# A change to a kernel

A Trainium2 kernel in Tile. Each change is traced through the code before it is run; then its result is given, and at the end why.

## The inputs

From the reference program:

~~~python
D_MODEL = 1024
BATCH = 1
SEQ = 512
DEPTH = 2
CHUNK = 64
N_MIXERS = 2
N_MAMBA = (DEPTH + 1) // 2
N_RWKV = DEPTH // 2
N_VRES = max(N_RWKV - 1, 0)
D_FF = 2816
FFN_HALF = 0.5
NORM_EPS = 1e-6
N_NORMS = 6
M_EXPAND = 2
M_D_INNER = M_EXPAND * D_MODEL
M_HEADDIM = 64
M_HEADS = M_D_INNER // M_HEADDIM
M_GROUPS = 8
M_HPG = M_HEADS // M_GROUPS
M_D_STATE = 128
M_D_CONV = 4
M_CONV_DIM = M_D_INNER + 2 * M_GROUPS * M_D_STATE
M_D_IN_PROJ = M_D_INNER + M_CONV_DIM + M_HEADS
M_DT_MIN = 0.001
M_DT_MAX = 0.1
M_NORM_EPS = 1e-5
R_HEAD = 64
R_HEADS = D_MODEL // R_HEAD
R_DECAY_LORA = 64
R_AAA_LORA = 64
R_MV_LORA = 32
R_GATE_LORA = 128
R_N_SHIFT = 6
R_LNX_EPS = 64e-5
R_L2_EPS = 1e-12
kernel_name = "hybrid_mamba2_rwkv7_macaron_sandwich"
_first_inputs = setup_inputs
_narrow_inputs = setup_inputs
~~~

The reference program's inputs, by name, type and shape:

~~~text
x: float32 [1, 512, 1024]
norms: float32 [2, 6, 1024]
ffn_w_in: float32 [2, 2, 1024, 5632]
ffn_w_out: float32 [2, 2, 2816, 1024]
m_in_proj: float32 [1, 1024, 6176]
m_conv_w: float32 [1, 4, 4096]
m_conv_b: float32 [1, 4096]
m_dt_bias: float32 [1, 32]
m_A_log: float32 [1, 32]
m_D: float32 [1, 32]
m_norm_w: float32 [1, 2048]
m_out_proj: float32 [1, 2048, 1024]
r_mix: float32 [1, 6, 1024]
r_w_rkv: float32 [1, 3, 1024, 1024]
r_w_o: float32 [1, 1024, 1024]
r_w0: float32 [1, 1024]
r_w1: float32 [1, 1024, 64]
r_w2: float32 [1, 64, 1024]
r_a0: float32 [1, 1024]
r_a1: float32 [1, 1024, 64]
r_a2: float32 [1, 64, 1024]
r_v0: float32 [0, 1024]
r_v1: float32 [0, 1024, 32]
r_v2: float32 [0, 32, 1024]
r_g1: float32 [1, 1024, 128]
r_g2: float32 [1, 128, 1024]
r_k_k: float32 [1, 1024]
r_k_a: float32 [1, 1024]
r_r_k: float32 [1, 16, 64]
r_lnx_w: float32 [1, 1024]
r_lnx_b: float32 [1, 1024]
~~~

## The kernel

This version passes the check below. Parts that the changes do not touch are left out, as marked.

~~~python
from contextlib import ExitStack
from itertools import chain
import numpy as np
import concourse.bass as bass
import concourse.bacc as bacc
import concourse.tile as tile
from concourse import mybir
from concourse.bass_utils import run_bass_kernel_spmd
F32 = mybir.dt.float32
F32R = mybir.dt.float32r
I32 = mybir.dt.int32
AF = mybir.ActivationFunctionType
ALU = mybir.AluOpType
ORDERED = {mybir.EngineType.Activation, mybir.EngineType.DVE, mybir.EngineType.Pool}
PSUM = bass.MemoryType.PSUM
DRAM = bass.MemoryType.DRAM
P = 128
T = 512
HT = 256
HALF = (slice(0, 256), slice(256, 512))
SLAB = 1024
D = 1024
KD = D // P
DFF = 2816
KF = DFF // P
EPS = 1e-6
# ... lines 27 to 49 left out
NP = 8
SQ = 8
S0 = "ttxxx"
S1 = "xxt"
SEQ = "s00ezN1x11NN10x110nxN00n0111222tt22NNx02x"
FIRST = "KlGlVltioHHtGGKziiGzK"
UNIT = "aagagahakkgaahtgkazvtaaoza"
UNIT_F = "afkkaghakgafgfhfafgfaavoafzttaaza"
DECAY = float(np.exp(-0.5))
REPS = 64e-5
def step(g, n=1):
# ... lines 61 to 68 stand in the diff
        self.pos = 0
        self.lo_eng = nc.vector
# ... lines 71 to 77 stand in the diff
    def _raw(self, i):
        ap = self.aps[i]
        n = ap.shape[-1]
# ... lines 81 to 107 stand in the diff
            made = i, self._parts(i, *t, self.nc.vector)
            yield
        self._send(*made)
        yield
    def _send(self, i, parts):
        for z, d in zip(parts, self.kept[i]):
            self.nc.sync.dma_start(d, z.bitcast(F32))
    def pause_after(self, n):
# ... lines 116 to 128 stand in the diff
        i = self.pos
        self.pos += 1
        self.prefetch(i)
        return self.parts[i]
class Stage:
    TAIL = 4
    def __init__(self, t, gi, scale):
# ... lines 136 to 152 stand in the diff
    def early(self, hf):
        return iter(())
# ... lines 155 to 164 stand in the diff
        for hf in range(2):
            for k in range(KD):
                self.pre_x(hf, k)
            self.ready(hf)
            for _ in self.head(hf):
                pass
    def add(self, hf, k, z):
        h = self.t.h[k][:, HALF[hf]]
        self.t.tt(h, h, z, ALU.add, self.nc.gpsimd if k % 2 else self.nc.vector)
    def body(self, nxt):
        raise NotImplementedError
class Trunk:
    def __init__(self, ctx, tc, ins, out, plan=("ffn0", "mamba", "ffn1", "ffn2", "rwkv", "ffn3")):
        nc = self.nc = tc.nc
        self.tc, self.ins = tc, ins
        self.const = ctx.enter_context(tc.tile_pool(name="const", bufs=1))
# ... lines 181 to 197 stand in the diff
        self.cst = self.const.tile([P, C_END], F32, tag="cst", name="cst")
        nc.scalar.dma_start(self.vec[:, :V_CW], ins["vec"][:, :V_CW])
        for hf in range(2):
            self.stream.load_ahead(hf + 1)
            for k in range(KD):
                nc.sync.dma_start(self.h[k][:, HALF[hf]], x[:, k, HALF[hf]])
        self.stream.load_ahead(4)
        nc.sync.dma_start(self.cst, ins["cst"])
        nc.sync.dma_start(self.vec[:, V_CW:], ins["vec"][:, V_CW:])
        self.ident = self.cst[:, C_ID:C_ID + P]
        self.ones = self.cst[:, C_ONE:C_ONE + P]
        self.tri = self.cst[:, C_TRI:C_TRI + P]
        self.fill = iter(())
        self.new_rs()
        first = stages[0]
        first.start()
        for i, st in enumerate(stages):
            st.body(stages[i + 1] if i + 1 < len(stages) else Output(self, out))
    def slot(self, name, dtype=F32):
        return self.slots.tile([P, T], dtype, tag="s", name=name)
    def bank(self, name):
        return self.ps.tile([P, T], F32, tag="ps", name=name)
    def mm(self, out, lhsT, rhs, start, stop=True):
        self.nc.tensor.matmul(out, lhsT, rhs, start=start, stop=stop, skip_group_check=True)
    def mm3(self, out, w, x, start, stop):
        self.mm(out, w[0], x[0], start, False)
        self.mm(out, w[0], x[1], False, False)
        self.mm(out, w[1], x[0], False, stop)
    def parts(self, t):
        hh, hl = self.slot("hh", F32R), self.slot("hl", F32R)
        self.nc.scalar.copy(hh, t)
        self.nc.vector.tensor_tensor(out=hl, in0=t, in1=hh.bitcast(F32), op=ALU.subtract)
        return hh, hl
    def tt(self, out, a, b, op, eng=None):
        (eng or self.nc.vector).tensor_tensor(out=out, in0=a, in1=b, op=op)
    def stt(self, out, a, s, b, op0, op1):
        self.nc.vector.scalar_tensor_tensor(out=out, in0=a, scalar=s, in1=b, op0=op0, op1=op1)
    def rsqrt(self, y, x):
        for _ in self.rsqrt_steps(y, x):
            step(self.fill)
# ... lines 238 to 244 stand in the diff
        self.tt(t, g, g, ALU.mult)
        self.stt(t, t, -3.562951, x, ALU.mult, ALU.mult)
        self.stt(g, t, 1.50227, g, ALU.add, ALU.mult)
        yield
        self.tt(t, g, g, ALU.mult)
        self.stt(t, t, 64.0 / 9.0, x, ALU.mult, ALU.mult)
        yield
        self.stt(t, t, -10.0 / 3.0, t, ALU.add, ALU.mult)
        self.stt(y, t, 5.0, g, ALU.add, ALU.mult)
        yield
    def new_rs(self):
        self.rs_bank = self.bank("rs_bank")
    def row_sums(self, ssq, nb, acc=None):
        acc = self.rs_bank if acc is None else acc
        for b in range(nb):
# ... lines 260 to 269 stand in the diff
    def row_spread(self, r, nb, rb=None):
        rb = self.rs_bank[:, HT:] if rb is None else rb
        for b in range(nb):
            self.mm(rb[:, b * P:(b + 1) * P], r[:, b:b + 1].broadcast_to([P, P]), self.ident, start=(b == 0))
        return rb
    def squares(self, hf, step, eng=None):
        res = []
        for k in range(KD):
            s2, h = self.slot("sq")[:, :HT], self.h[k][:, HALF[hf]]
            if k % 2 and not eng:
                self.tt(s2, h, h, ALU.mult)
            else:
                self.nc.scalar.square(s2, h)
            if k % step:
                self.tt(res[-1], res[-1], s2, ALU.add, eng or (self.nc.vector if hf else self.nc.gpsimd))
# ... lines 285 to 291 stand in the diff
        deep = tail == 8 < nk
        whole = wide or not (side or deep)
        place, pairs, banks = {}, {}, []
        def by_tile(ms):
            for m in ms:
                b = self.bank(f"acc{m}")
                banks.append(b)
                for hf in range(2):
                    place[hf, m] = b[:, HALF[hf]]
        def by_half(hf, mps):
            for mp in mps:
                b = pairs[hf, mp] = self.bank(f"acc{hf}{mp}")
                for j in range(2):
                    place[hf, 2 * mp + j] = b[:, HALF[j]]
        if whole:
            by_tile(range(2 * len(mps)))
        else:
            for hf in range(1 if side else 2):
                by_half(hf, mps)
        one_half = bool(side) and not wide
        side = side or iter(())
        def cols(m, k):
            c = (k % 2 * 4 + m % 4 if wide else m) * P
            return slice(c, c + P)
        def mm(hf, m, k, w, x):
            c = cols(m, k)
            self.mm3(place[hf, m], [a[:, c] for a in w], [a[:, HALF[hf]] for a in x],
                     k == 0 and (hf, m // 2) in pairs and m % 2 == 0, k == nk - 1)
        def mm_all(m, k, w, x):
            c = cols(m, k)
            self.mm3(banks[m], [a[:, c] for a in w], x, k == 0, k == nk - 1)
        slab = lambda k: self.stream.get() if k % 2 == 0 or not wide else ws[-1]
        ws, xs = [], []
        order = ExitStack()
        if wide:
            order.enter_context(self.tc.manual_schedule(engines=ORDERED))
        for k in range(nk):
            if deep and k == nk - tail:
                self.stream.pause_after(tail)
            if not deep or k < nk - tail:
                ws.append(slab(k))
            xs.append(get(k))
            if k < nk - tail:
                for m in range(2 * len(mps)):
                    if whole:
                        mm_all(m, k, ws[-1], xs[-1])
                    else:
# ... lines 339 to 344 stand in the diff
                    step(side)
        for _ in side:
            pass
        order.close()
        def products(hf, ms):
            for m in ms:
                for k in range(nk - tail, nk):
                    mm(hf, m, k, ws[k], xs[k])
        def across(hf, mps, ks=range(0 if wide else nk - tail, nk)):
            for k in ks:
                if k == len(ws):
                    ws.append(slab(k))
                for mp in mps:
                    for m in (2 * mp, 2 * mp + 1):
                        mm(hf, m, k, ws[k], xs[k])
        tg, sqs = [[], []], [None, None]
        def square(sq, hf, m):
            nc.scalar.square(sq[:, HALF[m % 2]], place[hf, m])
        def squared(hf, mp, sq=None):
            if sq is None:
# ... lines 365 to 371 left out
            if mp:
                self.tt(sq, sqs[hf], sq, ALU.add, eng)
            if mp == 3:
                self.tt(sq[:, HALF[0]], sq[:, HALF[0]], sq[:, HALF[1]], ALU.add)
# ... lines 376 to 379 left out
        def scale_tile(hf, m):
            if m % 2 == 0:
                tg[hf].append(self.slot("tg"))
            g = self.vec[:, gi * 8 + m:gi * 8 + m + 1]
            nc.vector.tensor_scalar(out=tg[hf][m // 2][:, HALF[m % 2]], in0=place[hf, m], scalar1=g, scalar2=None,
                                    op0=ALU.mult)
        def evac(hf, mp):
            squared(hf, mp)
            scaled(hf, mp)
# ... lines 389 to 395 stand in the diff
                v = tg[hf][mp].rearrange("p (j t) -> p j t", j=2)
                self.tt(v, v, rb.unsqueeze(1).broadcast_to([P, 2, HT]), ALU.mult)
            times(0)
            if last:
                times(1)
            yield
            for mp in range(4):
                for k in (2 * mp, 2 * mp + 1):
                    nxt.add(hf, k, tg[hf][mp][:, HALF[k % 2]])
                if mp < 3 - last:
                    times(mp + 1 + last)
                for k in (2 * mp, 2 * mp + 1):
                    nxt.pre_x(hf, k)
                yield
            yield from nxt.early(hf)
        def run(ops):
            for i in ops:
# ... lines 413 to 416 left out
                elif i in "012":
                    nxt.pair(int(i))
                elif i in "st":
                    self.stream.lo_eng = nc.vector if i == "s" else nc.gpsimd
                    self.stream.parts_ahead(len(self.stream.parts) - self.stream.pos + 1)
                    self.stream.lo_eng = nc.vector
                else:
                    if i == "N":
                        self.fill = xa
                    step({"x": xa, "y": xb, "q": pb}.get(i, nb))
                    self.fill = iter(())
        with self.tc.manual_schedule(engines=ORDERED):
            if wide:
# ... lines 430 to 435 left out
                self.stream.pause_after(nk // 2)
# ... lines 437 to 441 left out
                for i in range(4):
                    across(1, (2,), range(i * nk // 4, (i + 1) * nk // 4))
# ... lines 444 to 447 left out
                self.stream.parts_ahead(4)
                evac(1, 3)
            else:
                if one_half:
                    by_half(1, mps)
                for mp in range(4):
                    if deep and mp % 2 == 0:
                        across(0, (mp, mp + 1))
                    elif tail < min(nk, 8):
# ... lines 457 to 473 left out
                for mp in range(4):
                    if deep:
                        for i in range(2):
                            ks = nk - tail + 4 * i
# ... lines 478 to 483 left out
                        if mp == 2:
                            self.stream.resume()
                            self.stream.hold = True
                            xa, xb, pb, nb = nxt.mixing(0), nxt.mixing(1), nxt.products(), norm(1)
# ... lines 488 to 492 left out
            self.stream.hold = True
            if deep:
                with self.tc.manual_schedule(engines=ORDERED | {mybir.EngineType.PE}):
                    run(SEQ)
                    for i in range((nxt.HEAD + nxt.MORE) // 2):
                        while nxt.done[i] < KD:
                            nxt.pair(i)
                    for _ in chain(xa, nb, xb, pb):
                        pass
            else:
                ha, nb = nxt.head(0), norm(1)
                step(na)
                nxt.ready(0)
                step(ha, 2)
                step(nb)
                step(ha, 2)
                step(nb)
                for _ in range(5):
                    step(ha)
                    step(nb)
                rows = next(iter(nxt.rows), iter(()))
                step(rows)
                self.stream.prefetch(self.stream.pos)
                nxt.ready(1)
                hb = nxt.head(1)
                step(hb, 5)
                step(rows)
                for _ in hb:
                    pass
            if not deep:
                self.stream.hold = False
                self.stream.prefetch()
    def proj(self, outs, x, t0, n, m=P, step=P, first=True, side=None):
        for k in range(KD):
            for o, w, c in outs:
                self.mm3(o, [a[:, c + k * step: c + k * step + m] for a in w], [a[:, t0:t0 + n] for a in x[k]],
                         first and k == 0, k == KD - 1)
            if side and k in (3, 7):
                next(side, None)
class Output(Stage):
    def __init__(self, t, out):
        self.t, self.nc, self.rows = t, t.nc, []
        self.o = out.rearrange("p (k t) -> p k t", k=KD)
    def add(self, hf, k, z):
        self.t.tt(z, z, self.t.h[k][:, HALF[hf]], ALU.add, self.nc.gpsimd if k % 2 else self.nc.vector)
        (self.nc.scalar if hf and k % 2 == 0 else self.nc.sync).dma_start(self.o[:, k, HALF[hf]], z)
    def pre_x(self, hf, k):
        pass
    def ready(self, hf):
        pass
    def head(self, hf):
# ... lines 544 to 552 stand in the diff
            self.hw = [t.stream.get() for _ in range(2 * self.HEAD)]
            self.hb, self.hid = [], {}
        banks = [t.bank("head") for _ in range(self.HEAD)]
        self.hb.append(banks)
        for k in range(KD):
            for j in range(self.HEAD):
                for i in range(2):
                    ms = slice(k * P, (k + 1) * P)
                    t.mm3(banks[j][:, HALF[i]], [a[:, ms] for a in self.hw[2 * j + i]],
                          [a[:, HALF[hf]] for a in self.x[k]], k == 0 and i == 0, k == KD - 1)
            yield
    def start(self):
        t = self.t
        t.stream.hold = True
        self.hb, self.hid, self.hw = [[t.bank("head") for _ in range(self.HEAD)] for _ in HALF], {}, []
        def tile(hf, m):
            for k in range(KD):
                t.mm3(self.hb[hf][m // 2][:, HALF[m % 2]], [a[:, k * P:(k + 1) * P] for a in self.hw[m]],
                      [a[:, HALF[hf]] for a in self.x[k]], k == 0 and m % 2 == 0, k == KD - 1)
        for hf in range(2):
            for k in range(KD):
                self.pre_x(hf, k)
                if hf == 0 and k in (1, 7):
                    self.hw.append(t.stream.get())
            for m in range(2):
                tile(hf, m)
        for m in range(2, 2 * self.HEAD):
            self.hw.append(t.stream.get())
            for hf in range(2):
                tile(hf, m)
        self.ready(0)
        self.ready(1)
        t.stream.hold = False
# ... lines 586 to 600 stand in the diff
                self.gate(j, HALF[hf], HT, [b[:, HALF[0]], b[:, HALF[1]]])
        def between():
            step(self.rows[1])
            yield
            gates(0)
            yield
            yield
            step(self.rows[1])
            gates(1)
# ... lines 610 to 630 stand in the diff
        return [ins["mdt"]] + [ins["min"][j] for j in range(48)] + [ins["mout"][j] for j in range(16)]
    def head(self, hf):
        t = self.t
        if hf == 0:
            self.hw = [t.stream.get() for _ in range(4)]
            self.dtb, self.xb, self.hb = t.bank("dt"), t.bank("x0"), []
        b = t.bank("head")
        self.hb.append(b)
        for k in range(KD):
            x = [a[:, HALF[hf]] for a in self.x[k]]
            t.mm3(self.dtb[:MH, HALF[hf]], [a[:, k * MH:(k + 1) * MH] for a in self.hw[0]], x,
                  k == 0 and hf == 0, k == KD - 1)
            for i in range(2):
                t.mm3(b[:, HALF[i]], [a[:, k * P:(k + 1) * P] for a in self.hw[1 + i]], x,
                      k == 0 and i == 0, k == KD - 1)
            t.mm3(self.xb[:, HALF[hf]], [a[:, k * P:(k + 1) * P] for a in self.hw[3]], x,
                  k == 0 and hf == 0, k == KD - 1)
            yield
    def softplus(self, out, x, n):
        t, nc = self.t, self.nc
        sm = lambda nm: t.small.tile([P, P], F32, tag="sp_" + nm, name=nm, bufs=1)[:, :n]
        e, s, q, p = sm("e"), sm("s"), sm("q"), sm("p")
        t.stt(e, x, -1.0, x, ALU.mult, ALU.max)
        nc.scalar.activation(e, e, AF.Exp, scale=-1.0)
        nc.vector.tensor_scalar(out=s, in0=e, scalar1=2.0, scalar2=None, op0=ALU.add)
# ... lines 656 to 659 left out
        for d in (15, 13, 11, 9, 7, 5, 3):
            t.stt(p, p, 1.0 / d, q, ALU.add, ALU.mult)
        t.stt(p, p, 1.0, s, ALU.add, ALU.mult)
        nc.vector.tensor_scalar(out=e, in0=x, scalar1=0.0, scalar2=None, op0=ALU.max)
        t.stt(out, p, 2.0, e, ALU.mult, ALU.add)
    def body(self, nxt):
        t, nc = self.t, self.nc
        vec, rs = t.vec, self.rs
        sm = lambda nm: t.small.tile([P, P], F32, tag="m_" + nm, name=nm, bufs=1)
        rows_d = t.dram.tile([2, MH, T], F32, tag="mrows", name="mrows")
        yn_d = t.dram.tile([2 * MG, P, T], F32, tag="myn", name="myn")
# ... lines 671 to 673 left out
        def conv(raws):
            a = [t.slot("conv") for _ in raws]
            w = lambda ti, j: vec[:, V_CW + ti * 4 + j: V_CW + ti * 4 + j + 1]
            for z, (raw, ti) in zip(a, raws):
                nc.scalar.activation(z, raw, AF.Identity, scale=w(ti, 3), bias=vec[:, V_CB + ti: V_CB + ti + 1])
            yield
            for z, (raw, ti) in zip(a, raws):
                for s in (1, 2, 3):
                    t.stt(z[:, s:], raw[:, :T - s], w(ti, 3 - s), z[:, s:], ALU.mult, ALU.add)
            yield
            for z in a:
                nc.scalar.activation(z, z, AF.Silu)
            yield a
        def scaled(bank):
            r = t.slot("raw")
            t.tt(r, bank, rs, ALU.mult)
            return r
        def start():
            yield
            step(self.rows[1])
            yield
            nc.scalar.activation(ea[:, :MH], vec[:, V_AL:V_AL + MH], AF.Exp)
            step(self.rows[1])
            dtr = t.slot("dtr")[:MH]
            t.tt(dtr, self.dtb[:MH], rs[:MH], ALU.mult)
            nc.vector.tensor_scalar(out=dtr, in0=dtr, scalar1=vec[:MH, V_DT:V_DT + 1], scalar2=None, op0=ALU.add)
            raw0 = [t.slot("raw") for _ in range(2)]
            for i in range(2):
                for hf in range(2):
                    t.tt(raw0[i][:, HALF[hf]], self.hb[hf][:, HALF[i]], rs[:, HALF[hf]], ALU.mult)
# ... lines 704 to 711 left out
            t.stt(c4(da), c4(dt), -1.0, ea[:, :MH].unsqueeze(1).broadcast_to([P, 4, MH]), ALU.mult, ALU.mult)
# ... lines 713 to 727 left out
            t.tt(ee, pa[:, P:2 * P], acum, ALU.subtract)
            nc.scalar.activation(ee, ee, AF.Exp)
            nc.scalar.activation(eend, pa[:, P:2 * P], AF.Exp)
            load(0)
# ... lines 732 to 736 left out
            xf = next(xc)
            for z in zs:
                nc.scalar.activation(z, z, AF.Silu)
            yield bcf + xf + zs
        rows, erows = {}, {}
        def load(g):
            rows[g], erows[g] = [], []
            for h in range(4 * g, 4 * g + 4):
                for i, lst in ((0, rows), (1, erows)):
                    lst[g].append(t.slot("row"))
                    nc.sync.dma_start(lst[g][-1], rows_d[i, h:h + 1, :].broadcast_to([P, T]))
        def ssd(g, Bf, Cf, x0, x1, z0, z1):
            heads = range(4 * g, 4 * g + 4)
            hs = slice(4 * g, 4 * g + 4)
            rw, er = rows.pop(g), erows.pop(g)
# ... lines 752 to 755 left out
            for c in range(4):
                cs = slice(c * P, (c + 1) * P)
                t.mm(pcb[:, cs], Bf[:, cs], Cf[:, cs], c == 0)
            bt, cb = t.slot("bt"), t.slot("cb")
            nc.scalar.copy(bt, pb)
# ... lines 761 to 763 left out
            for cp in range(2):
                px = t.bank("xT")
                for c in range(2):
                    for q, xf in enumerate((x0, x1)):
                        nc.tensor.transpose(px[:, (2 * c + q) * P:(2 * c + q + 1) * P],
                                            xf[:, (2 * cp + c) * P:(2 * cp + c + 1) * P], t.ident)
# ... lines 770 to 776 left out
            for hl, h in enumerate(heads):
                r = rw[hl]
                for c in range(4):
                    nc.vector.tensor_scalar(out=r[:, c * P:(c + 1) * P], in0=r[:, c * P:(c + 1) * P],
                                            scalar1=acum3[:, c, h:h + 1], scalar2=0.0, op0=ALU.subtract, op1=ALU.min)
                nc.scalar.activation(r, r, AF.Exp)
            for r, e in zip(rw, er):
# ... lines 784 to 787 left out
            for c in range(3):
# ... lines 789 to 791 left out
                if c == 0:
                    nc.scalar.copy(s, pst[:, :256])
                else:
                    v = lambda z: z.rearrange("p (h d) -> p h d", h=4)
                    t.tt(v(s), v(st[-1]), eend3[:, c, hs].unsqueeze(2).broadcast_to([P, 4, 64]), ALU.mult)
                    t.tt(s, s, pst[:, :256], ALU.add)
# ... lines 798 to 800 left out
            for q, (xf, zf) in enumerate(((x0, z0), (x1, z1))):
                py = t.bank("y")
                for c in range(4):
                    for part in range(2):
                        if part and not c:
                            continue
# ... lines 807 to 815 left out
                t.stt(y, xf, vec[:, V_D + 2 * g + q: V_D + 2 * g + q + 1], py, ALU.mult, ALU.add)
                t.tt(y, y, zf, ALU.mult, nc.gpsimd)
                s2 = t.slot("sq")
                nc.scalar.square(s2, y)
                ys.append(y)
                sqs.append(s2)
            if g + 1 < MG:
                load(g + 1)
            t.tt(sqs[0], sqs[0], sqs[1], ALU.add, nc.gpsimd)
# ... lines 825 to 827 left out
            r = t.row_rstd(4, 1.0 / 256, MEPS, ga)
            yield
            rb = t.row_spread(r, 4, t.bank("g_rb"))
            for q in range(2):
                nw = vec[:, V_NW + 2 * g + q: V_NW + 2 * g + q + 1]
                t.stt(ys[q], ys[q], nw, rb, ALU.mult, ALU.mult)
                nc.sync.dma_start(yn_d[2 * g + q], ys[q])
            yield
        def project(side=None):
# ... lines 837 to 840 left out
        def ahead(loads, parts):
# ... lines 842 to 847 left out
        order = ExitStack()
        order.enter_context(t.tc.manual_schedule(engines=ORDERED))
        t.stream.lo_eng = nc.gpsimd
        first = start()
        next(first)
        last = project(first)
        o = project(first)
        for _ in range(2):
            first.send(last)
            last, o = o, project()
# ... lines 858 to 885 left out
        def get(k):
            ahead(k + 5, k + 3)
            return yp[k]
# ... lines 889 to 895 left out
class Rwkv(Stage):
    HEAD = 4
    MORE = 2
    TAIL = 8
    def slabs(self):
# ... lines 901 to 908 left out
    def early(self, hf):
# ... lines 910 to 922 left out
    def mix(self, i, sl, xs, head=False):
        t, nc, prev = self.t, self.nc, None
        a, b = max(sl.start, 1), sl.stop
        def split(k, m, x):
# ... lines 927 to 948 left out
    def mixing(self, hf):
        t = self.t
        sl = HALF[hf]
# ... lines 952 to 974 left out
    def keys(self, hf, k, i=None):
        t, sl = self.t, HALF[hf]
# ... lines 977 to 981 left out
    def body(self, nxt):
        t, nc = self.t, self.nc
        vec = t.vec
# ... lines 985 to 1019 left out
        t.stream.split_ahead = 3
        t.stream.pause_after(27 - len(self.pk))
        def col_sums(acc, j, sq, np=NP):
            n = sq.shape[1]
            t.mm(acc[:2 * np, :n], sel[:, 16 * j:16 * j + 2 * np], sq, j == 0, j == np - 1)
        def zeros():
            rs = t.slot("rh", F32R), t.slot("rl", F32R)
# ... lines 1027 to 1052 left out
        def low_weights():
# ... lines 1054 to 1056 left out
            for z in (self.om, vec[:, V_MIX:V_MIX + 48]):
                m = z.rearrange("p (i k) -> p k i", k=KD)[:, :, 1::3]
                parts = []
# ... lines 1060 to 1076 left out
        order = ExitStack()
        order.enter_context(t.tc.manual_schedule(engines=ORDERED))
        t.stream.hold = True
# ... lines 1080 to 1094 left out
        hid = t.slot("lh")
# ... lines 1096 to 1101 left out
        t.stream.hold = False
        t.stream.prefetch()
        step(ka, 3)
        for _ in mx:
# ... lines 1106 to 1134 left out
        def decay(i):
            sg, al, e, _ = st[i]
# ... lines 1137 to 1140 left out
        def operands(i):
            en, al, e, rows = st.pop(i)
            k = ks.pop(i)
            ar = t.stream.split.tile([P, SLAB], F32, tag="whi", name="ars")
            bk = t.stream.split.tile([P, SLAB], F32, tag="wlo", name="bks")
            kr, m = t.slot("kr"), t.slot("m")
            nc.scalar.activation(m, al, AF.Identity, scale=hka[:, i:i + 1], bias=ka1[:, i:i + 1])
            nc.scalar.activation(al, al, AF.Identity, scale=-0.5, bias=half[:, 0:1])
            t.stt(kr, k, nkk[:, i:i + 1], rows, ALU.mult, ALU.mult)
            t.tt(m, m, k, ALU.mult, nc.gpsimd)
            t.tt(far(bk), qs(m), qs(en), ALU.mult, nc.gpsimd)
            a4, k4, e4 = near(ar), qs(kr), qs(e)
            t.tt(a4[:, :, :, 1:], k4[:, :, :, 1:], e4[:, :, :, :63], ALU.mult)
            nc.scalar.copy(a4[:, :, :, 0:1], k4[:, :, :, 0:1])
            b5 = abd[i % 2].rearrange("p (q s h t) -> p q s h t", q=4, s=2, h=2)
            for h in range(2):
                hp = slice(h * 64, h * 64 + 64)
                nc.scalar.copy(b5[hp, :, :, h, :], a4[hp])
            t.tt(al, al, kr, ALU.mult)
            t.tt(near(bk), qs(al), qs(en), ALU.mult)
            nc.scalar.copy(epc[:, i, :], c8(e)[:, :, 63])
            st[i] = ar, bk, e
# ... lines 1163 to 1174 left out
        def keep(i, pm):
            gs = t.slot("gs")
            nc.scalar.copy(gs, pm)
            nc.sync.dma_start(gd[:, :, i, :], gs.rearrange("p (c t) -> p c t", c=4))
        def invert():
            tm = [t.stream.raw.tile([P, 32, 32], F32, tag="raw", name="tm") for _ in range(2)]
# ... lines 1181 to 1191 left out
            for s in range(1, 31):
                n = 31 - s
                for b in range(2):
                    t3 = tp[:, b, :s * n].rearrange("p (r t) -> p r t", r=s)
# ... lines 1196 to 1207 left out
        def buffers(gq):
            z2 = [t.stream.split.tile([P, SLAB], F32, tag=tag, name="arb") if gq else
                  t.stream.raw.tile([P, SLAB], F32, tag="raw", name="arb") for tag in ("whi", "wlo")]
# ... lines 1211 to 1217 left out
        units = {}
        part = lambda z, il: z[il // 2][:, (il % 2) * 256:(il % 2 + 1) * 256]
        def load(cq, gq):
            un = units[cq, gq] = {"ar": [], "bk": []}
            for j in range(2):
                for nm, src in (("ar", ard), ("bk", bkd)):
                    z = t.slot(nm)
                    nc.sync.dma_start(z.rearrange("p (i x) -> p i x", i=2), src[cq, gq, :, 2 * j:2 * j + 2, :])
                    un[nm].append(z)
            for il in range(4):
                for h in range(2):
                    hp = slice(64 * h, 64 * h + 64)
                    nc.sync.dma_start(arb[gq][il][hp].rearrange("p (c h t) -> p c h t", c=2, h=2)[:, :, h, :],
                                      ard[cq, gq, hp, il, :].rearrange("p (c t) -> p c t", c=2))
# ... lines 1232 to 1242 left out
        def prep(cq, gq):
# ... lines 1244 to 1344 left out
        for n in range(2 * NP):
# ... lines 1346 to 1385 left out
            if n >= 2 * NP - 2:
                if n == 2 * NP - 2:
                    side = prep(0, 0)
                steps("ggvhhkkk" if n % 2 else "gg")
        for _ in inv:
            pass
        gh, y_n = [], []
        def gates():
# ... lines 1394 to 1396 left out
            hid = t.slot("lg")
# ... lines 1398 to 1401 left out
        def places():
            for gq in range(2):
                inverses(0, gq)
                yield
            y_n.extend(zeros() for _ in range(2))
            yield
        second = prep(0, 1)
        side = {**side, **{c.upper(): z for c, z in second.items()}, "l": gates(), "i": places()}
        def advance(cq, gq):
# ... lines 1411 to 1415 left out
            for c2 in range(2):
# ... lines 1417 to 1429 left out
                xs = t.slot("xs")
# ... lines 1431 to 1438 left out
                for il in range(4):
                    cs = slice(il * P, (il + 1) * P)
# ... lines 1441 to 1458 left out
        def finish(hf):
            sl = HALF[hf]
            acc = t.bank("vacc")
# ... lines 1462 to 1469 left out
            ms, r = (t.slot(nm)[:2 * NP, :HT] for nm in ("ms", "rr"))
# ... lines 1471 to 1488 left out
        def split(i, sl):
# ... lines 1490 to 1494 left out
        with t.tc.manual_schedule(engines=ORDERED | {mybir.EngineType.PE}):
            steps(FIRST)
            for j in range(NP - 1):
# ... lines 1498 to 1501 left out
                side = prep(*us[j + 1]) if j else second
                steps(UNIT if j < 4 else UNIT_F, a=advance(*us[j]), f=fin)
        t.stream.resume()
        for _ in fin:
# ... lines 1506 to 1509 left out
        def last():
# ... lines 1511 to 1517 left out
def layouts(inputs):
# ... lines 1519 to 1525 left out
    tiles = w[:, :6144].reshape(KD, P, 48, P).transpose(2, 1, 0, 3)
    order = []
# ... lines 1528 to 1545 left out
    sl = lambda v: v.reshape(KD, P, -1).transpose(1, 0, 2).reshape(P, -1)
# ... lines 1547 to 1552 left out
    one = lambda m: m.astype(np.float32)
    strict, incl, same = one(i < j), one(i <= j), np.kron(np.eye(2), np.ones((64, 64))).astype(np.float32)
# ... lines 1555 to 1565 left out
        np.eye(P, dtype=np.float32), np.ones((P, P), np.float32), np.triu(np.ones((P, P), np.float32)),
    ], axis=1)
    return {k: np.ascontiguousarray(v) for k, v in a.items()}
def kernel(**inputs):
    nc = bacc.Bacc("TRN2", target_bir_lowering=False, num_devices=1)
    arrays = layouts(inputs)
    ins = {k: nc.dram_tensor(f"in_{k}_dram", v.shape, mybir.dt.from_np(v.dtype), kind="ExternalInput").ap()
# ... lines 1573 to 1579 left out
~~~

## The check

Each version is built for the chip and then run in the instruction-level simulator with its race detector on. The run must end, and the outputs must be finite and agree with the reference within bounds. A version can fail by a data race, a semaphore race, a deadlock, NaN or inf, wrong values, a read of memory that it has not written, or a refusal by the build. The simulator fills memory that was never written with NaN and refuses most reads of bytes that still belong to an earlier tile. Tile gives a tile its slot at its first write; tiles of one tag take their slots in the order in which the code first writes them, while other ready work may be reordered; a deadlock over slots is found when the kernel is built.

## Change 1, to the kernel above

~~~diff
--- before.py
+++ after.py
@@ -61,8 +61,8 @@
     for _ in range(n):
         next(g, None)
 class Stream:
-    def __init__(self, nc, raw, split, dram, aps, stored, ahead=6, split_ahead=4):
-        self.nc, self.raw, self.split, self.aps = nc, raw, split, aps
+    def __init__(self, nc, raw, split, dram, aps, stored, own, ahead=6, split_ahead=4):
+        self.nc, self.raw, self.split, self.aps, self.own = nc, raw, split, aps, own
         self.kept = {i: [dram.tile([P, SLAB], F32, tag=f"{z}{i}", name=f"{z}_d") for z in ("khi", "klo")]
                      for i in range(stored[0], stored[0] + stored[1])}
         self.loaded, self.parts = [], []
@@ -71,7 +71,7 @@
         self.ahead, self.split_ahead = ahead, split_ahead
         self.limit = len(aps)
         self.hold = False
-    def _load(self, upto):
+    def load(self, upto):
         while len(self.loaded) < min(upto + 1, self.limit):
             i = len(self.loaded)
             self.loaded.append(None if i in self.kept else self._raw(i))
@@ -81,27 +81,33 @@
         t = self.raw.tile([P, SLAB], F32, tag="raw", name=f"raw{i}")
         self.nc.sync.dma_start(t[:, :n], ap)
         return t, n
-    def _places(self, i):
+    def places(self, i=""):
         return [self.split.tile([P, SLAB], F32R, tag=z, name=f"{z}{i}") for z in ("whi", "wlo")]
     def _parts(self, i, t, n, eng):
-        hi, lo = self._places(i)
+        hi, lo = self.places(i)
         self.nc.scalar.copy(hi[:, :n], t[:, :n])
         eng.tensor_tensor(out=lo[:, :n], in0=t[:, :n], in1=hi[:, :n].bitcast(F32), op=ALU.subtract)
         return hi, lo
     def _split(self, upto):
         while len(self.parts) < min(upto + 1, self.limit):
             i = len(self.parts)
-            self._load(i)
+            if i in self.own:
+                self.parts.append(None)
+                continue
+            self.load(i)
             if i in self.kept:
-                parts = self._places(i)
+                parts = self.places(i)
                 for z, d in zip(parts, self.kept[i]):
                     self.nc.sync.dma_start(z.bitcast(F32), d)
             else:
                 parts = self._parts(i, *self.loaded[i], self.lo_eng)
             self.parts.append(parts)
-    def store(self):
+    def raws(self, i):
+        self.load(i + 1)
+        return [t for t, _ in self.loaded[i:i + 2]]
+    def store(self, first, n):
         made = None
-        for i in self.kept:
+        for i in list(self.kept)[first:first + n]:
             t = self._raw(i)
             if made:
                 self._send(*made)
@@ -116,13 +122,13 @@
         self.limit = self.pos + n
     def resume(self):
         self.limit = len(self.aps)
-        self._load(self.pos + 3)
+        self.load(self.pos + 3)
     def prefetch(self, i=None):
         i = self.pos - 1 if i is None else i
-        self._load(i if self.hold else i + self.ahead)
+        self.load(i if self.hold else i + self.ahead)
         self._split(i if self.hold else i + self.split_ahead)
     def load_ahead(self, n):
-        self._load(self.pos - 1 + n)
+        self.load(self.pos - 1 + n)
     def parts_ahead(self, n):
         self._split(self.pos - 1 + n)
     def get(self):
@@ -136,17 +142,22 @@
         self.t, self.nc, self.gi, self.scale, self.rows = t, t.nc, gi, scale, []
     def slabs(self):
         raise NotImplementedError
+    def own(self):
+        return ()
     def pre_x(self, hf, k):
         t, sl = self.t, HALF[hf]
         if hf == 0:
             if k == 0:
                 self.x, self.sqs, self.rows = [], [], []
                 self.rs = t.slot("rs")
+                self.gamma = self.factors()
             self.x.append((t.slot("xh", F32R), t.slot("xl", F32R)))
-        g = t.vec[:, self.gi * 8 + k: self.gi * 8 + k + 1]
+        g = self.gamma[:, k:k + 1]
         xh, xl = self.x[k]
         self.nc.scalar.mul(xh[:, sl], t.h[k][:, sl], g)
         t.stt(xl[:, sl], t.h[k][:, sl], g, xh[:, sl].bitcast(F32), ALU.mult, ALU.subtract)
+    def factors(self):
+        return self.t.vec[:, self.gi * 8:self.gi * 8 + 8]
     def ready(self, hf):
         self.sqs.append(self.t.squares(hf, SQ, None if hf else self.nc.gpsimd))
         self.rows.append(self.rms_rows(hf))
@@ -155,10 +166,14 @@
     def rms_rows(self, hf):
         t = self.t
         t.row_sums(self.sqs[hf], 2)
-        r = t.row_rstd(2, 1.0 / D, EPS)
+        r = t.row_rstd(2, 1.0 / D, EPS, keep=self.keep(hf))
         yield
-        self.nc.scalar.copy(self.rs[:, HALF[hf]], t.row_spread(r, 2))
+        self.spread(self.rs[:, HALF[hf]], t.row_spread(r, 2))
         yield
+    def keep(self, hf):
+        return None
+    def spread(self, out, rows):
+        self.nc.scalar.copy(out, rows)
     def head(self, hf):
         raise NotImplementedError
     def start(self):
@@ -181,17 +196,20 @@
         self.small = ctx.enter_context(tc.tile_pool(name="small", bufs=4))
         self.ps = ctx.enter_context(tc.tile_pool(name="ps", bufs=8, space=PSUM))
         self.dram = ctx.enter_context(tc.tile_pool(name="dram", bufs=1, space=DRAM))
-        raw = ctx.enter_context(tc.tile_pool(name="raw", bufs=4))
+        raw = ctx.enter_context(tc.tile_pool(name="raw", bufs=5))
         split = ctx.enter_context(tc.tile_pool(name="split", bufs=8))
         self.slots = ctx.enter_context(tc.tile_pool(name="slots", bufs=56))
         make = {"ffn": Ffn, "mam": Mamba, "rwk": Rwkv}
         gis = {"ffn0": 0, "mamba": 2, "ffn1": 4, "ffn2": 6, "rwkv": 8, "ffn3": 10}
         stages = [make[p[:3]](self, gis[p], 0.5 if p[0] == "f" else 1.0) for p in plan]
         slabs = [s.slabs() for s in stages]
-        at = [p[:3] for p in plan].index("rwk")
+        base = [sum(map(len, slabs[:i])) for i in range(len(plan))]
+        own = set()
+        for b, s in zip(base, stages):
+            s.base = b
+            own |= {b + i for i in s.own()}
         self.stream = Stream(nc, raw, split, self.dram, [ap for z in slabs for ap in z],
-                             (sum(map(len, slabs[:at])) + 9, 16))
-        self.store = iter(self.stream.store())
+                             (base[plan.index("rwkv")] + 9, 16), own)
         self.h = [self.slot("h") for _ in range(KD)]
         x = ins["x"].rearrange("p (k t) -> p k t", k=KD)
         self.vec = self.const.tile([P, V_END], F32, tag="vec", name="vec")
@@ -238,7 +256,7 @@
     def rsqrt_steps(self, y, x):
         nc = self.nc
         p, n = x.shape
-        t, g = (self.slot(nm)[:p, :n] if n > 64 else self.small.tile([P, 64], F32, tag=nm, name=nm)[:p, :n]
+        t, g = (self.slot(nm)[:p, :n] if n > 32 else self.small.tile([P, 32], F32, tag=nm, name=nm)[:p, :n]
                 for nm in ("rs_t", "rs_g"))
         nc.vector.tensor_scalar(out=g.bitcast(I32), in0=x.bitcast(I32), scalar1=-0.5, scalar2=float(0x5E8239ED),
                                 op0=ALU.mult, op1=ALU.add)
@@ -260,10 +278,13 @@
             for j, s in enumerate(ssq):
                 self.mm(acc[:, b:b + 1], s[:, b * P:(b + 1) * P], self.ones[:, 0:1],
                         start=(b == 0 and j == 0), stop=(j == len(ssq) - 1))
-    def row_rstd(self, nb, mean, eps, acc=None):
+    def row_rstd(self, nb, mean, eps, acc=None, keep=None):
         acc = self.rs_bank if acc is None else acc
-        ms = self.small.tile([P, 32], F32, tag="ms", name="ms")[:, :nb]
-        self.nc.vector.tensor_scalar(out=ms, in0=acc[:, :nb], scalar1=mean, scalar2=eps, op0=ALU.mult, op1=ALU.add)
+        ms = self.small.tile([P, 32], F32, tag="ms", name="ms")[:, :nb] if keep is None else keep
+        if isinstance(eps, float):
+            self.nc.vector.tensor_scalar(out=ms, in0=acc[:, :nb], scalar1=mean, scalar2=eps, op0=ALU.mult, op1=ALU.add)
+        else:
+            self.stt(ms, acc[:, :nb], mean, eps, ALU.mult, ALU.add)
         r = self.small.tile([P, 32], F32, tag="rr", name="rr")[:, :nb]
         self.rsqrt(r, ms)
         return r
@@ -285,7 +306,7 @@
             else:
                 res.append(s2)
         return res
-    def out_phase(self, get, nk, gi, scale, nxt, side=None, wide=False):
+    def out_phase(self, get, nk, gi, scale, nxt, side=None, wide=False, eps=None, more=iter(())):
         nc = self.nc
         mps = range(2) if wide else range(4)
         tail = nk if side and not wide else 0 if wide else nxt.TAIL
@@ -339,6 +360,8 @@
                         for hf in range(2):
                             mm(hf, m, k, ws[-1], xs[-1])
                 step(side)
+                if k % 2:
+                    step(more)
             elif one_half:
                 for m in range(KD):
                     mm(0, m, k, ws[-1], xs[-1])
@@ -389,7 +412,7 @@
         last = isinstance(nxt, Output)
         def norm(hf):
             self.row_sums([sqs[hf]], 2)
-            r = self.row_rstd(2, 1.0 / D / scale ** 2, EPS / scale ** 2)
+            r = self.row_rstd(2, 1.0 / D / scale ** 2, eps[hf] if eps else EPS / scale ** 2)
             yield
             rb = self.row_spread(r, 2)
             def times(mp):
@@ -544,9 +567,25 @@
         return iter(())
 class Ffn(Stage):
     HEAD = 2
+    OWN = 5
+    KEPT = (0, 1, KF - 2, KF - 1)
     def slabs(self):
         f = {0: 0, 4: 1, 6: 2, 10: 3}[self.gi]
         return [self.t.ins["win"][f, j] for j in range(2 * KF)] + [self.t.ins["wout"][f, j] for j in range(KF)]
+    def own(self):
+        return range(2 * self.OWN, 2 * KF)
+    def factors(self):
+        t = self.t
+        g = t.small.tile([P, KD], F32, tag="gamma", name="gamma", bufs=2)
+        self.nc.vector.tensor_scalar(out=g, in0=t.vec[:, self.gi * 8:self.gi * 8 + 8], scalar1=-1.0, scalar2=None,
+                                     op0=ALU.mult)
+        self.eps = []
+        return g
+    def keep(self, hf):
+        self.eps.append(self.t.small.tile([P, 2], F32, tag="eps", name="eps"))
+        return self.eps[hf]
+    def spread(self, out, rows):
+        self.nc.scalar.mul(out, rows, -1.0)
     def head(self, hf):
         t = self.t
         if hf == 0:
@@ -586,15 +625,38 @@
         t.stream.prefetch()
     def gate(self, j, sl, n, gu):
         t = self.t
-        g, u = t.slot("g")[:, :n], t.slot("u")[:, :n]
+        g = t.slot("g")[:, :n]
         if j not in self.hid:
             self.hid[j] = t.slot("hid")
         t.tt(g, gu[0], self.rs[:, sl], ALU.mult)
         self.nc.scalar.activation(g, g, AF.Silu)
-        t.tt(u, gu[1], self.rs[:, sl], ALU.mult)
-        t.tt(self.hid[j][:, sl], g, u, ALU.mult)
+        t.stt(self.hid[j][:, sl], gu[1], -1.0, g, ALU.mult, ALU.mult)
+    def park(self, j):
+        if j not in self.KEPT:
+            self.nc.sync.dma_start(self.hid_d[j], self.hid.pop(j))
+    def fetch(self, j):
+        if j < KF and j not in self.hid:
+            self.hid[j] = self.t.slot("hid")
+            self.nc.sync.dma_start(self.hid[j], self.hid_d[j])
+    def sums(self, k):
+        t, nc = self.t, self.nc
+        f = []
+        for q in (k, k + 4):
+            f.append(t.slot("xf"))
+            nc.scalar.mul(f[-1], t.h[q], self.gamma[:, q:q + 1])
+        (y11, y12), (y21, y22) = ([z[:, sl] for sl in HALF] for z in f)
+        ts = [t.slot("tf") for _ in range(2)]
+        (t1, t2), (t3, t4) = ([z[:, sl] for sl in HALF] for z in ts)
+        t.tt(t1, y11, y12, ALU.subtract)
+        t.tt(t3, y22, y12, ALU.subtract)
+        t.stt(t2, y22, -1.0, t1, ALU.mult, ALU.subtract)
+        t.stt(t4, y21, -1.0, t2, ALU.mult, ALU.subtract)
+        for z in ts:
+            self.tsum.append(t.parts(z))
     def body(self, nxt):
-        t = self.t
+        t, nc = self.t, self.nc
+        self.hid_d = t.dram.tile([KF, P, T], F32, tag=f"hid{self.gi}", name="hid_d")
+        self.tsum, self.w = [], {}
         def gates(hf):
             for j in range(self.HEAD):
                 b = self.hb[hf][j]
@@ -610,21 +672,138 @@
         for _ in self.rows[0]:
             pass
         side = between()
+        prep = None
         order = ExitStack()
         order.enter_context(t.tc.manual_schedule(engines=ORDERED))
-        for j in range(self.HEAD, KF):
+        ahead = t.stream.ahead
+        t.stream.ahead = 4
+        for j in range(self.HEAD, self.OWN):
             gu = []
             for i in range(2):
                 gu.append(t.bank("gu"))
                 t.proj([(gu[i], t.stream.get(), 0)], self.x, 0, T, side=side)
-            if j == self.HEAD:
-                order.close()
-            if self.gi == 6:
-                step(t.store)
-            if j == KF - 1:
-                early = [t.parts(self.hid[k]) for k in range(2)]
+            for k in {self.HEAD: (0,), self.HEAD + 1: (1, 2), self.HEAD + 2: (3,)}.get(j, ()):
+                self.sums(k)
+            if j == self.OWN - 1:
+                prep = self.operands(j + 1)
+                step(prep, 3)
             self.gate(j, slice(0, T), T, gu)
-        t.out_phase(lambda k: early[k] if k < 2 else t.parts(self.hid[k]), KF, self.gi + 1, self.scale, nxt)
+            self.park(j)
+        order.close()
+        with t.tc.manual_schedule(engines=ORDERED | {mybir.EngineType.PE}):
+            self.units(prep)
+        t.stream.ahead = ahead
+        t.out_phase(self.get, KF, self.gi + 1, self.scale, nxt, eps=self.eps_out(), more=self.store())
+    def store(self):
+        first, n = {0: (0, 6), 4: (6, 5), 6: (11, 5)}.get(self.gi, (0, 0))
+        return self.t.stream.store(first, n) if n else iter(())
+    def eps_out(self):
+        for e in self.eps:
+            self.nc.vector.tensor_scalar(out=e, in0=e, scalar1=EPS / self.scale ** 2, scalar2=None, op0=ALU.mult)
+        return self.eps
+    def get(self, k):
+        self.fetch(k + 4)
+        return self.first[k] if k < len(self.first) else self.t.parts(self.hid.pop(k))
+    def operands(self, j):
+        t, nc = self.t, self.nc
+        gate, up = t.stream.raws(self.base + 2 * j)
+        a11, a12, a21, a22 = gate[:, :T], gate[:, T:], up[:, :T], up[:, T:]
+        sums = [t.stream.raw.tile([P, SLAB], F32, tag="raw", name="sums") for _ in range(2)]
+        s1, s2, s3, s4 = (z[:, c:c + T] for z in sums for c in (0, T))
+        t.stream.load(self.base + 2 * j + 3)
+        (g_h, g_l), (u_h, u_l), (s_h, s_l), (r_h, r_l) = w = [t.stream.places() for _ in range(4)]
+        self.w[j] = {1: (w[0], 0), 2: (w[0], T), 4: (w[1], 0), 5: (w[2], 0), 6: (w[2], T), 7: (w[3], 0), 3: (w[3], T)}
+        def low(lo, x, hi):
+            t.tt(lo, x, hi.bitcast(F32), ALU.subtract)
+        nc.scalar.copy(g_h, gate)
+        t.tt(s1, a21, a22, ALU.add)
+        t.tt(s2, s1, a11, ALU.add)
+        yield
+        nc.scalar.copy(s_h, sums[0])
+        t.tt(s3, a11, a21, ALU.add)
+        t.tt(s4, a12, s2, ALU.add)
+        yield
+        nc.scalar.copy(u_h[:, :T], a22)
+        low(g_l, gate, g_h)
+        low(u_l[:, :T], a22, u_h[:, :T])
+        yield
+        low(s_l, sums[0], s_h)
+        nc.scalar.copy(r_h, sums[1])
+        low(r_l, sums[1], r_h)
+        yield
+    def units(self, prep):
+        t, nc = self.t, self.nc
+        A, B = HALF
+        xs = {1: [[z[:, A] for z in self.x[k]] for k in range(4)], 2: [[z[:, A] for z in self.x[k + 4]] for k in range(4)],
+              3: [[z[:, B] for z in self.x[k + 4]] for k in range(4)]}
+        for q, o, sl in ((5, 0, A), (6, 0, B), (7, 1, A), (4, 1, B)):
+            xs[q] = [[z[:, sl] for z in self.tsum[2 * k + o]] for k in range(4)]
+        self.x, self.tsum = [], []
+        one, two, side, diff = {}, {}, {}, {}
+        def product(j, q, out, first, last):
+            if j not in self.w:
+                return
+            (hi, lo), c = self.w[j].pop(q)
+            for k in range(4):
+                cs = slice(c + k * P, c + (k + 1) * P)
+                t.mm3(out(j), [hi[:, cs], lo[:, cs]], xs[q][k], first and k == 0, last and k == 3)
+        r1, r2, r5 = lambda j: one[j][:, A], lambda j: two[j][:, A], lambda j: two[j][:, B]
+        inside = lambda j: self.OWN <= j < KF
+        self.first = []
+        for _ in prep:
+            pass
+        for j in range(self.OWN, KF + 2):
+            y, z = j - 1, j - 2
+            if inside(j):
+                one[j], two[j], side[j], diff[j] = t.bank("one"), t.bank("two"), t.slot("side"), t.slot("diff")[:, A]
+                product(j, 1, r1, True, False)
+                nc.scalar.copy(side[j][:, A], r1(j))
+            if inside(y):
+                t.tt(diff[y], diff[y], r1(y), ALU.add)
+            if inside(j):
+                product(j, 5, r5, True, False)
+                nc.scalar.copy(diff[j], r5(j))
+            if inside(z):
+                g = side[z]
+                t.tt(g, two[z], g, ALU.add)
+                t.tt(g, g, self.rs, ALU.mult)
+            nxt = self.operands(j + 1) if inside(j + 1) else self.out_parts(j)
+            step(nxt)
+            if inside(y):
+                product(y, 4, r1, False, True)
+            if inside(z):
+                nc.scalar.activation(g, g, AF.Silu)
+            step(nxt)
+            if inside(j):
+                product(j, 6, r1, False, False)
+                product(j, 2, r2, False, True)
+                nc.scalar.copy(side[j][:, B], r1(j))
+            step(nxt)
+            if inside(z):
+                hid = self.hid[z] = t.slot("hid")
+                t.tt(hid[:, A], g[:, A], r1(z), ALU.mult)
+                t.tt(hid[:, B], g[:, B], diff[z], ALU.mult)
+                self.park(z)
+                for d in (one, two, side, diff):
+                    del d[z]
+            if inside(y):
+                product(y, 3, r5, False, True)
+            step(nxt)
+            if inside(j):
+                product(j, 7, r1, False, False)
+    def out_parts(self, j):
+        t, n = self.t, 2 * (j - KF + 1)
+        t.stream.pos = self.base + 2 * KF
+        if j > KF:
+            return
+        for i in range(2):
+            self.fetch(2 + n + i)
+            t.stream.load_ahead(n + i + 2)
+            t.stream.parts_ahead(n + i + 1)
+            yield
+            if j == KF:
+                self.first.append(t.parts(self.hid.pop(i)))
+            yield
 class Mamba(Stage):
     def slabs(self):
         ins = self.t.ins
~~~

### Trace

Step 1, the hunks in order.
- `Stream.__init__` takes `own`. `_load`, `_places` become `load`, `places`. `_split` appends `None` for own slabs. New `raws(i)`. `store(first, n)` walks a slice of `kept`.
- `Stage`: `own`, `factors`, `keep`, `spread`; `self.gamma` replaces the `vec` column.
- `Trunk`: tag "raw" goes from 4 to 5 slots; `base` and `own` are formed.
- `rsqrt_steps`: small tiles are 32 wide instead of 64, larger ones go to slots.
- `row_rstd`: `keep` as destination, `eps` may be a tile.
- `out_phase`: `eps`, `more`; `norm` uses `eps[hf]`.
- `Ffn`: negated gamma, kept mean squares, negated rs, `park`/`fetch` through DRAM, `sums`, `operands`, `units`, `out_parts`; seven products of half blocks replace eight.

Step 2. Are the signs right? Let y = -gamma·h. `sums` gives t1 = y11-y12, t3 = y22-y12, t2 = -y22-t1, t4 = -y21-t2. `operands` gives s1 = a21+a22, s2 = s1+a11, s3 = a11+a21, s4 = a12+s2. Gate half A: a11·y11 + a12·y21, from `two` A plus `side` A, is -gate; rs is negated by `spread`, so g is right. Gate half B: p1+p6+p5+p3. Coefficients with t2 = -y22-y11+y12 and t1 = y11-y12: the s1 terms give s1(t1+t2-...) ; p6 = (s1+a11)t2, p5 = s1·t1, p3 = (a12+s1+a11)y22. The s1 sum is t2+t1+y22 = 0; a11 gives y11+t2+y22 = y12; a12 gives y22. The result is a11·y12 + a12·y22, as wanted.
Up half A: p1+p6+p7+p4. a11: y11+t2+t3 = y11-y22-y11+y12+y22-y12 = 0. a21: t2+t3 = -y11. a22: t2+t4 = -y21. That is +up. Up half B, `diff` = p5+p1+p6+p7: a21: t1+t2+t3 = -y12; a22: t1+t2 = -y22; a11: 0. Also +up. The algebra holds.

Step 3. Does dropping rs from up stay right? `hid` lacks a factor s per token; the following norm with EPS/s² restores it. `keep` holds mean+EPS = 1/s², and `eps_out` multiplies by `EPS / self.scale ** 2`. The columns are the same two 128-token blocks of half hf. Right. `gate` uses `-1.0` on gu[1] = -up. Right.

Step 4. PSUM flags. `product(j, 1, r1, True, False)` starts bank `one`; 6, 7, 4 follow without start. `product(j, 5, r5, True, False)` clears the bits of the whole bank `two`; product 2 then goes to its A half with bits clear and overwrites, which is the first idiom of the Trainium skill's PSUM page. Product 3 adds to B. Bank count: one and two for j, y, z is six of eight. `diff[y] += r1(y)` sits after product 7 of y and before product 4. Correct contents each time.

Step 5. Tags whi/wlo, 8 slots. In iteration j, w[j] holds four, y still holds w1 and w3, and g_h of j+1 makes seven; product 4 of y precedes s_h. It fits.

Step 6. Tag "raw", 5 slots. Who holds them when `operands(5)` first runs, in ffn0 with base 0? Before the body `prefetch()` with ahead 6 and pos 4 has loaded to slab 9. Then `t.stream.ahead = 4`, and hold is False (`start` ends with `t.stream.hold = False`).
- j=2: get(4) loads to 8, get(5) to 9. Slabs 8 and 9 are split by then, their raw slots free up after the split.
- j=3: get(6) does `self.load(... i + self.ahead)` = load(10), get(7) load(11).
- j=4: get(8) load(12), get(9) load(13).
Own is `range(2 * self.OWN, 2 * KF)` = 10..43, so `_split` appends `None` for 10 to 13 and reads none of those raw tiles. Four raw slots are held: 10, 11, 12, 13.

Step 7. Then, still at j=4, `step(prep, 3)`. `raws(10)` calls load(11): nothing new. `sums` makes two tile() calls in tag "raw", no slot yet. `t.stream.load(self.base + 2 * j + 3)` = load(13): nothing new. First write of sums[0]: `t.tt(s1, a21, a22, ALU.add)`, which takes the fifth slot. s1, s2 are its halves, as `for z in sums for c in (0, T)` yields.
After the first yield: `t.tt(s3, a11, a21, ALU.add)` is the first write of sums[1], a sixth tile. Which of the five can be released before it?
- Slab 10 (`gate`): s3 itself reads a11, s4 reads a12, and `low(g_l, gate, g_h)` comes later.
- Slab 11 (`up`): s3 reads a21; the u_h copy and low(u_l) come later.
- Slabs 12, 13: their readers are in `operands(6)`, issued in `units`, behind this on the vector engine; nothing else reads them.
- sums[0]: `t.tt(s4, a12, s2, ALU.add)` and `low(s_l, sums[0], s_h)` come after s3.
None can. s3 waits for a slot whose release waits on s3 or on instructions behind it.

Step 8. Could the scheduler escape? The body holds `manual_schedule(engines=ORDERED)`, with DVE in ORDERED, so low(...) cannot pass s3, and slabs 10 and 11 are read by s3 anyway. Could the loads of 12 and 13 be delayed behind sums? Tiles of one tag are first written in the order the code writes them, and those DMAs come in get(8) and get(9), before sums. Could `limit` hold the loads? In ffn0 it is `len(aps)`, no pause precedes. So the cycle stands.

Step 9. Is only the first unit affected? For `operands(6)`, raws 12 and 13 are in, `load(15)` writes 14 and 15 before s1 writes sums[0], as slots go at the first write. Order 12, 13, 14, 15, sums[0], sums[1]: again six tiles for five slots, with 14 and 15 unread until `operands(7)`. The shortage recurs at every unit with two slabs still to load, so step 7 is no start-up accident.

Step 10. Remaining places, briefly. `park` sends hid 2 to 19 to `hid_d`; `fetch(2)` onward reads them back after those writes, and KEPT 0, 1, 20, 21 stay in slots. `out_parts(21)` sets pos to base+44 and splits wout slabs 0 and 1, at 22 slabs 2 and 3. Gpsimd gets no PSUM operand in the new code. `stt` in `gate` has one PSUM tensor input; `t.tt(g, two[z], g)` one. SBUF grows by one 4 KiB raw slot and small tiles; const widths lie in lines left out, so that total cannot be formed.

Step 11. Weighing. Algebra, PSUM flags, banks and split slots close. The raw tag needs six live tiles and has five, in the first FFN, on every schedule. A space refusal remains possible but unseen. The forecast is that the build will find a deadlock over the slots of tag "raw" at the first write of sums[1] in `operands(5)`.

Verdict before the run: it deadlocks (chance of passing: 10 in 100).

### Result

The version deadlocked.

~~~text
DeadlockException: Deadlock detected!
Tile sums_790 (needed by I-803, InstTensorTensor from kernel.py::250) is waiting for a slot of tag 'raw' of pool 'raw' (bufs=5); all of that tag's slots are held by raw10_622, raw11_649, raw12_718, raw13_745, sums_789.
If the tiles on a line above must be live at the same time, raise bufs= for their tag or give some of them another tag.
  line 1754, in kernel: with tile.TileContext(nc) as tc, ExitStack() as ctx:
~~~

## Trying a fix

Steps 6 and 7 found it: sums_790 is sums[1] of operands(5); raw10_622, raw11_649, raw12_718, raw13_745 and sums_789 hold the five slots. Two early slabs is one too many. One fits, in the loop and, for step 9's recurrence, in operands; raws(i) loads the second later.

~~~diff
--- before.py
+++ after.py
@@ -677,5 +677,5 @@
         order.enter_context(t.tc.manual_schedule(engines=ORDERED))
         ahead = t.stream.ahead
-        t.stream.ahead = 4
+        t.stream.ahead = 3
         for j in range(self.HEAD, self.OWN):
             gu = []
@@ -711,5 +711,5 @@
         sums = [t.stream.raw.tile([P, SLAB], F32, tag="raw", name="sums") for _ in range(2)]
         s1, s2, s3, s4 = (z[:, c:c + T] for z in sums for c in (0, T))
-        t.stream.load(self.base + 2 * j + 3)
+        t.stream.load(self.base + 2 * j + 2)
         (g_h, g_l), (u_h, u_l), (s_h, s_l), (r_h, r_l) = w = [t.stream.places() for _ in range(4)]
         self.w[j] = {1: (w[0], 0), 2: (w[0], T), 4: (w[1], 0), 5: (w[2], 0), 6: (w[2], T), 7: (w[3], 0), 3: (w[3], T)}
~~~

Before sums[1] the tag now holds slabs 10, 11, 12 and sums[0], so the fifth slot is free. Slab 13 comes with raws(12) and takes a slot that operands(5) gives back; each later unit repeats this. Slab 45 comes through load_ahead in out_parts, before its split. No space is added over the failing version. What weighs against a pass is a slot shortage under tag "s" that the deadlock hid. Chance of passing: 80 in 100.

The patched version passed the check.

The build goes through and the outputs pass; the patched version was not run on a chip. The patch cures the fault: at each first write in tag "raw" at most five tiles must be live. It gives up part of the prefetch: the second slab of the next unit is requested only when that unit's `operands` begins. Both edits ran together, so neither is proven alone. The passing check also clears the forecast's doubts about space and tag "s".

## Why change 1 failed

The deciding rule is that tiles which must be live together cannot outnumber the slots of their tag; a write whose slot depends on readers at or behind itself never gets one. It follows from the code and the message confirms it. Before change 1, the stream read each slab it loaded into a raw slot in that slab's own split, which needs no further raw slot.

On a chip. The build stops while the instructions are being ordered, so no program exists and nothing reaches a chip.

The trace in hindsight. Step 7 decided it, with the loading count of step 6, and both hold. Step 9 was not tested by the failing run, since the build stopped earlier; the patched version changes `operands` as well, so it does not test that step alone. The patched version adds no tile, so its pass also settles the doubt in step 11: the space of the failing version was no obstacle. Step 10 formed no SBUF total, because constant widths lie in left-out lines. Its claim that SBUF also grows by small tiles is wrong on balance: the change narrows `rs_t` and `rs_g` from 64 to 32 columns, which over two tags of 4 slots saves 1 KiB per partition, more than the new `gamma` and `eps` tiles take. No second fault showed.

To carry over. When a change makes tiles wait longer for their last reader or adds tiles to their tag, count the tiles that must be live at each first write of that tag, the new one and prefetched ones included, against `bufs`.
